# A change to a kernel

A Trainium2 kernel in Tile for eight cores. Each change is traced through the code before it is run; then its result is given, and at the end why.

## The inputs

From the reference program:

~~~python
D_MODEL = 1024
BATCH = 1
SEQ = 256
DEPTH = 1
HEAD_DIM = 64
NSA_HEADS = 8
NSA_KV_GROUPS = 2
NSA_REP = NSA_HEADS // NSA_KV_GROUPS
CMP_BLOCK = 32
CMP_STRIDE = 16
CMP_HIDDEN = 128
SLC_BLOCK = 64
SLC_TOP = 16
NSA_WINDOW = 512
NSA_QBLOCK = 64
FORCE_SCORE = 1.0e4
DIL_CONFIGS = ((128, 1), (512, 4), (2048, 16))
DIL_GROUPS = 3
DIL_HEADS_PER_GROUP = 4
DIL_HEADS = DIL_GROUPS * DIL_HEADS_PER_GROUP
DIL_QBLOCK = 128
D_FF = 2816
CONV_WIDTH = 3
RMS_EPS = 1e-6
NEG_INF = -1e30
D_IN = (NSA_HEADS * HEAD_DIM + 6 * NSA_KV_GROUPS * HEAD_DIM + 3 * NSA_HEADS
        + 3 * DIL_HEADS * HEAD_DIM + 2 * D_MODEL)
kernel_name = "hybrid_nsa_dilated_gated_merge"
_drawn_inputs = setup_float32
def setup_float32(seed: int = 0) -> dict:
    key = jax.random.key(0)
    ks = jax.random.split(key, 20)
    f = jnp.float32
    dh = HEAD_DIM
    def nrm(k, shape, scale):
        return jax.random.normal(k, shape, f) * scale
    return {
        "x": jax.random.normal(ks[0], (BATCH, SEQ, D_MODEL), f),
        "g_mix": 1.0 + nrm(ks[1], (DEPTH, D_MODEL), 0.01),
        "w_in": nrm(ks[2], (DEPTH, D_MODEL, D_IN), D_MODEL ** -0.5),
        "pe_cmp_k": nrm(ks[3], (DEPTH, CMP_BLOCK, dh), 0.1),
        "w_cmp_k1": nrm(ks[4], (DEPTH, CMP_BLOCK * dh, CMP_HIDDEN), (CMP_BLOCK * dh) ** -0.5),
        "w_cmp_k2": nrm(ks[5], (DEPTH, CMP_HIDDEN, dh), CMP_HIDDEN ** -0.5),
        "pe_cmp_v": nrm(ks[6], (DEPTH, CMP_BLOCK, dh), 0.1),
        "w_cmp_v1": nrm(ks[7], (DEPTH, CMP_BLOCK * dh, CMP_HIDDEN), (CMP_BLOCK * dh) ** -0.5),
        "w_cmp_v2": nrm(ks[8], (DEPTH, CMP_HIDDEN, dh), CMP_HIDDEN ** -0.5),
        "w_proj_nsa": nrm(ks[9], (DEPTH, NSA_HEADS * dh, D_MODEL), (NSA_HEADS * dh) ** -0.5),
        "w_proj_dil": nrm(ks[10], (DEPTH, DIL_HEADS_PER_GROUP * dh, D_MODEL), (DIL_HEADS_PER_GROUP * dh) ** -0.5),
        "w_out": nrm(ks[11], (DEPTH, D_MODEL, D_MODEL), D_MODEL ** -0.5),
        "g_ffn": 1.0 + nrm(ks[12], (DEPTH, D_MODEL), 0.01),
        "w_up": nrm(ks[13], (DEPTH, D_MODEL, 2 * D_FF), D_MODEL ** -0.5),
        "conv_w": nrm(ks[14], (DEPTH, CONV_WIDTH, D_FF), CONV_WIDTH ** -0.5),
        "conv_b": nrm(ks[15], (DEPTH, D_FF), 0.01),
        "w_down": nrm(ks[16], (DEPTH, D_FF, D_MODEL), D_FF ** -0.5),
        "g_final": 1.0 + nrm(ks[17], (D_MODEL,), 0.01),
    }
def setup_float32(seed=0):
    import zlib
    import numpy as np
    out = dict(_drawn_inputs(seed))
    spreads = {}
    factors = {'g_mix': 8.0,
     'pe_cmp_k': 8.0,
     'pe_cmp_v': 9.743,
     'g_ffn': 30.866,
     'conv_b': 41.613,
     'g_final': 33.064}
    for name, (base, spread) in spreads.items():
        noise = np.random.default_rng([zlib.crc32(name.encode()), seed]).standard_normal(out[name].shape)
        drawn = base * np.exp(spread * noise) if base else spread * noise
        out[name] = __import__('jax').numpy.asarray(drawn.astype(out[name].dtype))
    for name, factor in factors.items():
        out[name] = (out[name] * factor).astype(out[name].dtype)
    return out
def setup_inputs():
    return {k: jnp.asarray(v).astype(jnp.bfloat16) for k, v in setup_float32(0).items()}
~~~

## The kernel

This version passes the check below.

~~~python
import ml_dtypes
import numpy as np
import concourse.bass as bass
from concourse import mybir
BF = mybir.dt.bfloat16
FH = mybir.dt.float16
F32 = mybir.dt.float32
ACTF = mybir.ActivationFunctionType
ALU = mybir.AluOpType
AX = mybir.AxisListType
GROUPS = [list(range(8))]
BIG = 1.0e30
EPS = 1e-6
DIL = ((128, 1), (512, 4), (2048, 16))
DBASE = 1304
def input_shard_spec():
    ax = ("core_a", "core_b", "hbm")
    return {
        "w_cmp_k1": (None, ax[1:], None),
        "w_cmp_v1": (None, ax[1:], None),
        "pe_cmp_k": (None, ax[1:], None),
        "pe_cmp_v": (None, ax[1:], None),
        "w_proj_nsa": (None, None, ax),
        "w_proj_dil": (None, None, ax),
        "w_out": (None, None, ax),
        "g_ffn": (None, ax),
        "w_down": (None, None, ax),
        "g_final": (ax,),
        "conv_b": (None, ax),
        "conv_w": (None, None, ax),
    }
def _tables():
    q = np.arange(128)[:, None]
    k = np.arange(256)[None, :]
    d = 128 + q - k
    mc = np.where(d >= 0, d, BIG)
    md = np.zeros((2, 128, 3, 256))
    for s in range(2):
        d = 128 * s + q - k
        for g, (w, r) in enumerate(DIL):
            md[s, :, g] = np.where((d >= 0) & (d % r == 0) & (d <= w), d, BIG)
    mcmp = np.full((128, 2, 32), BIG)
    cval = np.zeros((128, 4))
    for i in range(2):
        for t in range(2):
            dd = 128 * t + q - (16 * np.arange(15)[None, :] + 31)
            mcmp[:, t, :15] = np.where(dd >= 0, dd, BIG)
            cval[:, 2 * i + t] = np.where(128 * t + q[:, 0] >= 31, 0.25, 0.0)
    tab = np.zeros((8, 128, 20), np.float32)
    dil_sl = (2.0 ** (-8.0 * np.arange(1, 13) / 12)).astype(np.float32).reshape(3, 4)
    for c in range(8):
        p = c // 2
        for i in range(2):
            tab[c, :, i] = -(2.0 ** -(2 * p + i + 1))
        for g in range(3):
            tab[c, :, 2 + g] = -dil_sl[g, p]
        tab[c, :, 8:12] = cval
        for j in range(4):
            tab[c, 32 * j:32 * j + 32, 13 + 2 * (j % 2) + j // 2] = 0.5
        tab[c, :, 12] = 0.125 if c < 3 else 1.0
    b = ml_dtypes.bfloat16
    return mc.astype(b), md.astype(b), mcmp.astype(b), tab
def kernel(tc, ins, outs):
    nc = tc.nc
    V, A, T, G, S = nc.vector, nc.scalar, nc.tensor, nc.gpsimd, nc.sync
    out = outs[0]
    mc_np, md_np, mcmp_np, tab_np = _tables()
    mc_d = nc.inline_tensor(mc_np, name="t_mc")
    md_d = nc.inline_tensor(md_np, name="t_md")
    mcmp_d = nc.inline_tensor(mcmp_np, name="t_mcmp")
    tab_d = nc.inline_tensor(tab_np, name="t_tab")
    idh_d = nc.inline_tensor(np.eye(128).astype(np.float16), name="t_idh")
    pid = S.partition_id()
    pp = pid // 2
    ss = pid % 2
    gg = pid // 4
    pid_pe = T.partition_id()
    ss_pe = pid_pe % 2
    pid_g = G.partition_id()
    ss_g = pid_g % 2
    pid_v = V.partition_id()
    gg_v = pid_v // 4
    ss_v = pid_v % 2
    coff_v = (pid_v % 4) * 8
    with tc.sbuf_pool(name="sb", bufs=1) as sb, tc.psum_pool(name="ps", bufs=1) as psp:
        def st(name, shape, dt=BF):
            return sb.tile(shape, dt, name=name)
        def ps(shape, dt=F32, tag="ps", bufs=5):
            return psp.tile(shape, dt, name=tag, tag=tag, bufs=bufs)
        def ld(name, shape, src, dt=BF, eng=S):
            t = st(name, shape, dt)
            eng.dma_start(out=t[:], in_=src)
            return t
        xin = ins["x"][0].rearrange("(t p) d -> p t d", p=128)
        win = ins["w_in"][0].rearrange("(p k) c -> p k c", p=128)
        x_sb = st("x_sb", [128, 2, 1024])
        S.dma_start(out=x_sb[:, 0, :], in_=xin[:, 0, :])
        A.dma_start(out=x_sb[:, 1, :], in_=xin[:, 1, :])
        eps = st("eps", [128, 1], F32)
        V.memset(eps[:], EPS)
        dmy = st("dmy", [128, 8], F32)
        A.activation(dmy[:, 0:1], eps[:], ACTF.Sqrt)
        idh = ld("idh", [128, 128], idh_d[:, :], FH, A)
        gmix_b = ld("gmix_b", [128, 8], ins["g_mix"][0].rearrange("(p k) -> p k", p=128), BF, A)
        wcb = st("wcb", [128, 8, 2, 64])
        S.dma_start(out=wcb[:, :, 0, :], in_=win[:, :, bass.ds(512 + gg * 64, 64)])
        S.dma_start(out=wcb[:, :, 1, :], in_=win[:, :, bass.ds(640 + gg * 64, 64)])
        tab = ld("tab", [128, 20], tab_d[bass.ds(pid, 1), :, :].rearrange("o p c -> (o p) c"), F32)
        wblk = st("wblk", [128, 8, 256])
        for h in range(2):
            S.dma_start(out=wblk[:, 4 * h:4 * h + 4, :], in_=win[:, 4 * h:4 * h + 4, bass.ds(DBASE + pid * 256, 256)])
        w1 = st("w1", [128, 8, 128])
        for kv, n in enumerate("kv"):
            S.dma_start(out=w1[64 * kv:64 * kv + 64, :, :], in_=ins[f"w_cmp_{n}1"][0].rearrange("(l d) c -> d l c", d=64))
        pe_b = st("pe_b", [8, 128])
        for kv, n in enumerate("kv"):
            S.dma_start(out=pe_b[:, 64 * kv:64 * kv + 64], in_=ins[f"pe_cmp_{n}"][0])
        wk = ld("wk", [128, 8, 64], win[:, :, bass.ds(768 + ss * 256 + gg * 64, 64)])
        wq = st("wq", [128, 8, 128])
        for h in range(2):
            S.dma_start(out=wq[:, 4 * h:4 * h + 4, :], in_=win[:, 4 * h:4 * h + 4, bass.ds(pp * 128, 128)])
        mc = ld("mc", [128, 256], mc_d[:, :])
        md = st("md", [128, 3, 256])
        S.dma_start(out=md[:], in_=md_d[bass.ds(ss, 1), :, :, :].rearrange("o p g k -> (o p) g k"))
        w2 = {n: ld("w2" + n, [128, 64], ins[f"w_cmp_{n}2"][0]) for n in "kv"}
        mcmp = ld("mcmp", [128, 2, 32], mcmp_d[:, :, :])
        def after(dma, what):
            tc.add_manual_dep(dma.ins, what.ins.name, mybir.DependencyInfo(mybir.DependencyClass.Sync, mybir.DependencyReason.DATA),
                              reason="late load")
        wvg = st("wvg", [128, 8, 134])
        wm = st("wm", [128, 8, 2, 128])
        cwr = st("cwr", [4, 352])
        wupA = [[st(f"wupA{h}{j}", [128, 4, 256]) for j in range(2)] for h in range(2)]
        wupB = [st(f"wupB{j}", [128, 8, 96]) for j in range(2)]
        wupi = ins["w_up"][0].rearrange("(k p) c -> p k c", p=128)
        def load_a(h, j):
            return S.dma_start(out=wupA[h][j][:], in_=wupi[:, 4 * h:4 * h + 4, bass.ds(2816 * j + pid * 352, 256)])
        def load_b(j):
            return S.dma_start(out=wupB[j][:], in_=wupi[:, :, bass.ds(2816 * j + 256 + pid * 352, 96)])
        wo = st("wo", [128, 8, 128])
        wo_src = ins["w_out"][0].rearrange("(p k) c -> p k c", p=128)
        def loads_mid(what):
            late = []
            def lda(t, src):
                late.append(S.dma_start(out=t, in_=src))
            lda(wvg[:, :, 128:134], win[:, :, bass.ds(1280 + pp * 6, 6)])
            lda(wvg[:, :, 0:64], win[:, :, bass.ds(896 + ss * 256 + gg * 64, 64)])
            lda(wvg[:, :, 64:128], win[:, :, bass.ds(DBASE + 2048 + pp * 64, 64)])
            for j in (1, 0):
                for h in range(2):
                    lda(wm[:, 4 * h:4 * h + 4, j, :], win[:, 4 * h:4 * h + 4, bass.ds(3608 + 1024 * j + pid * 128, 128)])
            wdl = st("wdl", [64, 4, 128])
            wna = st("wna", [128, 4, 128])
            gffn_b = st("gffn_b", [128, 1])
            lda(gffn_b[:], ins["g_ffn"][0].rearrange("(p o) -> p o", o=1))
            lda(cwr[0:3, :], ins["conv_w"][0])
            lda(cwr[3:4, :], ins["conv_b"][:, :])
            lda(wdl[:], ins["w_proj_dil"][0].rearrange("(k p) c -> p k c", p=64))
            lda(wna[:], ins["w_proj_nsa"][0].rearrange("(k p) c -> p k c", p=128))
            for h in range(2):
                lda(wo[:, 4 * h:4 * h + 4, :], wo_src[:, 4 * h:4 * h + 4, :])
            late.append(load_a(0, 0))
            for d in late:
                after(d, what)
            return wdl, wna, gffn_b
        GC = st("GC", [128, 8, 30], F32)
        GD = st("GD", [64, 8, 256], FH)
        G1b = st("G1b", [64, 8, 128])
        G1 = [st(f"G1_{t}", [128, 8, 128]) for t in range(2)]
        G2 = [st(f"G2_{t}", [128, 8, 128]) for t in range(2)]
        G3 = [st(f"G3_{t}", [128, 8, 128]) for t in range(2)]
        GS = st("GS", [128, 8, 2], F32)
        G4 = [st(f"G4_{i}", [128, 8, 256]) for i in range(2)] + [st(f"G4_{2 + t}", [128, 6, 128]) for t in range(2)]
        GF = [st(f"GF_{t}", [128, 8, 1], F32) for t in range(2)]
        G5 = [st(f"G5_{t}", [128, 8, 128]) for t in range(2)]
        every = [GC, GD, G1b, *G1, *G2, *G3, GS, *G4, *GF, *G5]
        with tc.collective(replica_groups=GROUPS, shared_outs=[e[:] for e in every], sems=len(every)) as cc:
            sems = iter(cc.sems)
            def gather(dst, payload):
                sem = next(sems)
                cc.remote_dma_broadcast_einops(dst[:], payload, remote_sem=sem, repeat="R p f -> S p R f")
                cc.wait_inc(sem, 16, acquire=[dst[:]])
            def gather_rows(dst, payload, k):
                sem = next(sems)
                cc.remote_dma_broadcast_einops(dst[:], payload, remote_sem=sem, repeat="R (a k) f -> S (R a) k f", sizes={"k": k})
                cc.wait_inc(sem, 16, acquire=[dst[:]])
            def a2a(dst, payload):
                sem = next(sems)
                cc.remote_dma_broadcast_einops(dst[:], payload, remote_sem=sem, rearrange="R P S F -> S P R F")
                cc.wait_inc(sem, 16, acquire=[dst[:]])
            def warm(n, src, w=256, tag="ps"):
                j = ps([128, 256], tag=tag, bufs=5 if tag == "ps" else 1)
                for _ in range(n):
                    T.matmul(j[:, 0:w], src[:, 0:128], src[:, 0:w], start=True, stop=True)
            E = mybir.EngineType
            ms = tc.manual_schedule(engines={E.PE, E.Activation, E.DVE, E.Pool})
            ms.__enter__()
            wrm = st("wrm", [128, 256])
            V.memset(wrm[:], 0.0)
            cl = st("cl", [128, 2])
            V.tensor_copy(cl[:, 0:1], wrm[:, bass.ds(coff_v, 1)])
            V.tensor_copy(cl[:, 1:2], wrm[:, bass.ds(gg_v, 1)])
            V.tensor_copy(cl[:, 0:1], wrm[:, bass.ds(ss_v, 1)])
            jd = ps([128, 64])
            T.matmul(jd[:], wrm[:, 0:128], wrm[:, bass.ds(ss_pe * 128, 64)], start=True, stop=True)
            gl = st("gl", [128, 1])
            G.tensor_copy(gl[:], wrm[:, bass.ds(ss_g, 1)])
            warm(13, wrm)
            nhalf = st("nhalf", [128, 2], F32)
            G.memset(nhalf[:], -0.5)
            gmix = st("gmix", [128, 8], F32)
            Vn = [st(f"Vn{t}", [128, 2, 192], FH) for t in range(2)]
            Vd = st("Vd", [128, 2, 2, 64], FH)
            hdk = st("hdk", [128, 32])
            hdv = st("hdv", [128, 4, 32])
            hdvf = st("hdvf", [128, 15], F32)
            ones = st("ones", [128, 128])
            onesh = st("onesh", [128, 128], FH)
            dg = st("dg", [128, 5, 128], FH)
            usb = st("usb", [128, 3, 258])
            z8 = st("z8", [128, 8], F32)
            junk_a = st("junk_a", [128, 2, 512])
            junk_v = st("junk_v", [128, 2, 512])
            sqa = st("sqa", [128, 2], F32)
            sqv = st("sqv", [128, 2], F32)
            sq = st("sq", [128, 2], F32)
            rs1 = st("rs1", [128, 2], F32)
            Drs = st("Drs", [128, 2, 128], FH)
            for t in range(2):
                A.activation(junk_a[:, t, :], x_sb[:, t, 0:512], ACTF.Square, scale=1.0 / 32, accum_out=sqa[:, t:t + 1])
                V.scalar_tensor_tensor(junk_v[:, t, :], x_sb[:, t, 512:1024], 1.0 / 1024, x_sb[:, t, 512:1024], ALU.mult, ALU.mult,
                                       accum_out=sqv[:, t:t + 1])
                V.scalar_tensor_tensor(sq[:, t:t + 1], sqv[:, t:t + 1], EPS, sqa[:, t:t + 1], ALU.add, ALU.add)
            rs0 = st("rs0", [128, 2], F32)
            for t in range(2):
                A.activation(rs0[:, t:t + 1], sq[:, t:t + 1], ACTF.Sqrt)
                V.reciprocal(rs1[:, t:t + 1], rs0[:, t:t + 1])
                V.tensor_scalar(Drs[:, t, :], idh[:], rs1[:, t:t + 1], None, ALU.mult)
            V.tensor_copy(gmix[:], gmix_b[:])
            hT = [st(f"hT{t}", [128, 8, 128], FH) for t in range(2)]
            for t in range(2):
                if t == 0:
                    pt = [ps([128, 5, 128], tag="sd", bufs=1), ps([128, 3, 128])]
                    dv = [(0, 5, pt[0])]
                else:
                    pt = [ps([128, 4, 128]), ps([128, 3, 128]), ps([128, 1, 128], tag="acc", bufs=1)]
                    dv = [(0, 4, pt[0]), (4, 5, pt[2])]
                nv = dv[-1][1]
                pk_ = [p_[:, k - a, :] for a, b, p_ in dv for k in range(a, b)] + [pt[1][:, k - nv, :] for k in range(nv, 8)]
                for k in (5, 0, 1, 6, 2, 3, 7, 4):
                    T.matmul(pk_[k], x_sb[:, t, k::8], Drs[:, t, :], start=True, stop=True, skip_group_check=True)
                for a, b, src in dv:
                    V.tensor_tensor(hT[t][:, a:b, :], src[:], gmix[:, a:b].rearrange("p (k o) -> p k o", o=1).to_broadcast([128, b - a, 128]), ALU.mult)
                for k in range(nv, 8):
                    A.activation(hT[t][:, k, :], pt[1][:, k - nv, :], ACTF.Copy, scale=gmix[:, k:k + 1])
            A.activation(dmy[:, 1:2], hT[1][:, 7, 0:1], ACTF.Exp, scale=0.0)
            for i in range(5):
                G.tensor_scalar(dg[:, i, :], idh[:], tab[:, i:i + 1], None, ALU.mult)
            G.memset(hdk[:], 0.0)
            G.memset(hdv[:], 0.0)
            G.memset(z8[:], 0.0)
            G.memset(usb[:, :, 0:2], 0.0)
            def proj(out_ap, w_of_k):
                for t in range(2):
                    for k in range(8):
                        T.matmul(out_ap[:, t * 128:(t + 1) * 128], w_of_k(k), hT[t][:, k, :], start=(t == 0 and k == 0),
                                 stop=(t == 1 and k == 7), skip_group_check=True)
            def projh(out_ap, w_of_k, t):
                for k in range(8):
                    T.matmul(out_ap, w_of_k(k), hT[t][:, k, :], start=(k == 0), stop=(k == 7))
            X = st("X", [128, 8, 15], FH)
            pc = ps([128, 272])
            proj(pc[:, 0:256], lambda k: wcb[:, k, :, :])
            payc = st("payc", [128, 30], F32)
            payd = st("payd", [64, 2, 2, 2, 256], FH)
            def hidden():
                for kv in range(2):
                    r = slice(64 * kv, 64 * kv + 64)
                    ph = ps([128, 15])
                    for l in range(8):
                        T.matmul(ph[:], w1[r, l, :], X[r, l, :], start=(l == 0), stop=(l == 7))
                    A.activation(payc[:, 15 * kv:15 * kv + 15], ph[:], ACTF.Copy)
                gather(GC, payc[:])
            def blk_mm(j):
                pb = [ps([128, 128]) for t in range(2)]
                for t in range(2):
                    projh(pb[t][:], lambda k: wblk[:, k, j * 128:(j + 1) * 128], t)
                return pb
            def blk_out(j, pb):
                last = None
                for hh in range(2):
                    r = slice(64 * hh, 64 * hh + 64)
                    s0, s1 = (pb[t][r, :].rearrange("p (o f) -> p o f", o=1).to_broadcast([64, 2, 128]) for t in range(2))
                    A.activation(payd[:, j, hh, :, 0:128], s0, ACTF.Copy, scale=tab[r, 12:13])
                    last = V.tensor_scalar(payd[:, j, hh, :, 128:256], s1, tab[r, 12:13], None, ALU.mult)
                return last
            pb = blk_mm(0)
            blk_out(0, pb)
            pe_ps = ps([128, 8])
            T.matmul(pe_ps[:], pe_b[:], idh[0:8, 0:8], start=True, stop=True)
            pe = st("pe", [128, 8], F32)
            V.tensor_copy(pe[:], pe_ps[:])
            V.tensor_tensor(X[:], pc[:, bass.ds(coff_v, 240)].rearrange("p (b l) -> p l b", l=16)[:, 0:8, :],
                            pe[:].rearrange("p (l o) -> p l o", o=1).to_broadcast([128, 8, 15]), ALU.add)
            pb = blk_mm(1)
            gate = blk_out(1, pb)
            hidden()
            a2a(GD, payd[:].rearrange("p a b c f -> p (a b c) f"))
            wdl, wna, gffn_b = loads_mid(gate)
            for t in range(2):
                G.memset(Vn[t][:, 0, :], 0.0)
            G.memset(ones[:], 1.0 / 1024)
            G.memset(onesh[:], 1.0)
            sps = [None, None]
            def bias(t):
                n = 128 * (t + 1)
                sps[t] = ps([128, 2, n])
                for i in range(2):
                    T.matmul(sps[t][:, i, :], dg[:, i, :], mc[:, 256 - n:256], start=(i == 0), stop=False, skip_group_check=True)
            D = [st(f"D{t}", [128, 2, 128], FH) for t in range(2)]
            Q = [st(f"Q{t}", [64, 2, 128], FH) for t in range(2)]
            kT = [st(f"kT{t}", [64, 128], FH) for t in range(2)]
            nm = [st(f"nm{t}", [128, 2], F32) for t in range(2)]
            P = [st(f"P{t}", [128, 2, 128 * (t + 1)], FH) for t in range(2)]
            l = [st(f"l{t}", [128, 2], F32) for t in range(2)]
            r = [st(f"r{t}", [128, 2], F32) for t in range(2)]
            def k_proj(t):
                pk = ps([64, 128])
                projh(pk[:], lambda k: wk[:, k, :], t)
                A.activation(kT[t][:], pk[:], ACTF.Copy)
            def q_mm(t):
                pq = ps([128, 128])
                projh(pq[:], lambda k: wq[:, k, :], t)
                return pq
            def q_out(t, pq):
                for i in range(2):
                    A.activation(Q[t][:, i, :], pq[64 * i:64 * i + 64, :], ACTF.Copy, scale=0.125)
            def score(t):
                for i in range(2):
                    for b in range(t + 1):
                        T.matmul(sps[t][:, i, b * 128:(b + 1) * 128], Q[t][:, i, :], kT[b][:], start=False, stop=(b == t), skip_group_check=True)
            def pexp(t, i):
                A.activation(P[t][:, i, :], sps[t][:, i, :], ACTF.Exp, bias=nm[t][:, i:i + 1], accum_out=l[t][:, i:i + 1])
            k_proj(0)
            pq = q_mm(0)
            bias(0)
            q_out(0, pq)
            z = st("z", [128, 2, 15], F32)
            z2 = st("z2", [128, 2, 15], F32)
            V.tensor_reduce(z[:], GC[:, bass.ds(gg_v * 4, 4), :].rearrange("p r (a b) -> p a b r", a=2), AX.X, ALU.add)
            k_proj(1)
            score(0)
            V.tensor_tensor(z2[:], z[:], z[:], ALU.mult)
            V.tensor_scalar(z2[:], z2[:], 0.044715, 1.0, ALU.mult, ALU.add)
            V.tensor_reduce(nm[0][:], sps[0][:], AX.X, ALU.max, negate=True)
            V.tensor_tensor(z2[:], z2[:], z[:], ALU.mult)
            sd = ps([128, 3, 256], tag="sd", bufs=1)
            for g in range(3):
                T.matmul(sd[:, g, :], dg[:, 2 + g, :], md[:, g, :], start=(g != 1), stop=False, skip_group_check=True)
            for g in range(3):
                T.matmul(sd[:, g, :], GD[:, g, bass.ds(ss_pe * 128, 128)], GD[:, 3 + g, :], start=False, stop=True, skip_group_check=True)
            pexp(0, 0)
            A.activation(z2[:], z2[:], ACTF.Tanh, scale=0.7978845608028654)
            pexp(0, 1)
            nmd = st("nmd", [128, 1], F32)
            V.tensor_reduce(nmd[:], sd[:], AX.XY, ALU.max, negate=True)
            V.scalar_tensor_tensor(hdk[:, 0:15], z2[:, 0, :], 1.0, z[:, 0, :], ALU.add, ALU.mult)
            G.tensor_tensor(hdvf[:], z2[:, 1, :], z[:, 1, :], ALU.mult)
            G.tensor_tensor(hdvf[:], hdvf[:], z[:, 1, :], ALU.add)
            G.tensor_copy(hdv[:, :, 0:15], hdvf[:].rearrange("p (o f) -> p o f", o=1).to_broadcast([128, 4, 15]))
            pq = q_mm(1)
            bias(1)
            q_out(1, pq)
            pvt = ps([128, 2, 2, 64], FH)
            for b in range(2):
                for g in range(2):
                    T.transpose(pvt[:, b, g, :], GD[:, 6 + g, b * 128:(b + 1) * 128], idh[0:64, 0:64])
            sc = ps([128, 4, 32])
            for j in range(4):
                T.matmul(sc[:, j, :], dg[:, j // 2, :], mcmp[:, j % 2, :], start=(j == 0), stop=False, skip_group_check=True)
            score(1)
            V.tensor_reduce(nm[1][:], sps[1][:], AX.X, ALU.max, negate=True)
            Pd = st("Pd", [128, 3, 256], FH)
            ld_ = st("ld_", [128, 1], F32)
            A.activation(Pd[:], sd[:], ACTF.Exp, bias=nmd[:], accum_out=ld_[:])
            A.activation(Vd[:], pvt[:], ACTF.Copy)
            pkv = ps([128, 96])
            pkc = pkv[0:64, 0:32]
            pvc = pkv[:, 32:96]
            T.matmul(pkc, w2["k"][:], hdk[:], start=True, stop=True, skip_group_check=True)
            T.matmul(pvc, hdv[:].rearrange("p a b -> p (a b)"), w2["v"][:], start=True, stop=True, skip_group_check=True)
            kcT = st("kcT", [64, 32], FH)
            V.tensor_scalar(kcT[:], pkc, 0.5, None, ALU.mult)
            V.reciprocal(ld_[:], ld_[:])
            V.reciprocal(r[0][:], l[0][:])
            Dd = st("Dd", [128, 128], FH)
            V.tensor_scalar(Dd[:], idh[:], ld_[:], None, ALU.mult)
            pvs = []
            def pv_mm(t):
                pv = ps([128, 134])
                pvs.append(pv)
                for k in range(8):
                    T.matmul(pv[:], hT[t][:, k, :], wvg[:, k, :], start=(k == 0), stop=(k == 7))
            def pv_out(t):
                A.activation(Vn[t][:, :, 64:128], pvs[t][:, 0:128].rearrange("p (a b) -> p a b", a=2), ACTF.Copy)
            pv_mm(0)
            for j in range(4):
                T.matmul(sc[:, j, :], Q[j % 2][:, j // 2, :], kcT[:], start=False, stop=True, skip_group_check=True)
            pv_mm(1)
            mcx = st("mcx", [128, 4], F32)
            sc_s = st("sc_s", [128, 4, 32], F32)
            sc_e = st("sc_e", [128, 4, 32], F32)
            V.tensor_reduce(mcx[:], sc[:], AX.X, ALU.max)
            tg = [st(f"tg{t}", [128, 6], F32) for t in range(2)]
            gw = [st(f"gw{t}", [128, 2], F32) for t in range(2)]
            gcm = st("gcm", [128, 2, 2], F32)
            pexp(1, 0)
            A.activation(tg[0][:], pvs[0][:, 128:134], ACTF.Tanh, scale=0.5)
            pexp(1, 1)
            A.activation(tg[1][:], pvs[1][:, 128:134], ACTF.Tanh, scale=0.5)
            V.tensor_tensor(sc_s[:], sc[:], mcx[:].rearrange("p (a o) -> p a o", o=1).to_broadcast([128, 4, 32]), ALU.subtract)
            vc_s = st("vc_s", [128, 64])
            A.activation(vc_s[:], pvc, ACTF.Copy)
            A.activation(sc_e[:], sc_s[:], ACTF.Exp)
            PT = [st(f"PT{t}", [128, 2, 128 * (t + 1)], FH) for t in range(2)]
            def gate_w(t, eng, off):
                eng.tensor_scalar(gw[t][:], tg[t][:, bass.ds(1 + off, 4)][:, 0:4:3], 1.0, 0.5, ALU.add, ALU.mult)
            def gate_c(t):
                V.scalar_tensor_tensor(gcm[:, :, t], tg[t][:, 0:6:3], 1.0, tab[:, 8 + t:12:2], ALU.add, ALU.mult)
            def nsa_d(t, i, eng):
                eng.tensor_scalar(D[t][:, i, :], idh[:], r[t][:, i:i + 1], gw[t][:, i:i + 1], ALU.mult, ALU.mult)
            gate_w(0, G, ss_g)
            nsa_d(0, 0, G)
            nsa_d(0, 1, G)
            gate_c(0)
            V.reciprocal(r[1][:], l[1][:])
            gate_w(1, V, ss_v)
            gate_c(1)
            VC = st("VC", [128, 2, 2, 64])
            G.tensor_tensor(VC[:], vc_s[:].rearrange("p (a b c) -> p a b c", a=1, b=1).to_broadcast([128, 2, 2, 64]),
                            tab[:, 13:17].rearrange("p (a b c) -> p a b c", a=2, b=2).to_broadcast([128, 2, 2, 64]), ALU.mult)
            pps = {}
            def nsa_p(t):
                pps[t] = ps([128, 2, 128]) if t == 0 else ps([128, 4, 128], tag="sd", bufs=1)
                for i in range(2):
                    for b in range(t + 1):
                        T.matmul(pps[t][:, i * (t + 1) + b, :], P[t][:, i, b * 128:(b + 1) * 128], D[t][:, i, :],
                                 start=True, stop=True, skip_group_check=True)
            def nsa_pv(t):
                for i in range(2):
                    for b in range(t + 1):
                        T.matmul(O_ps[t][:], Vn[b][:, 0, 64 - 64 * i:192 - 64 * i],
                                 PT[t][:, i, b * 128:(b + 1) * 128], start=(i == 0 and b == 0), stop=False, skip_group_check=True)
            sg = st("sg", [128, 2, 256], F32)
            pzs = {}
            def merge_mm(j, ts=(0, 1), ks=range(8)):
                if j not in pzs:
                    pzs[j] = ps([128, 256])
                for t in ts:
                    for k in ks:
                        T.matmul(pzs[j][:, t * 128:(t + 1) * 128], wm[:, k, j, :], hT[t][:, k, :], start=(t == 0 and k == 0),
                                 stop=(t == 1 and k == 7), skip_group_check=True)
                return pzs[j]
            def merge_act(j, pz):
                A.activation(sg[:, j, :], pz[:], ACTF.Tanh, scale=0.5)
                G.tensor_scalar(sg[:, j, :], sg[:, j, :], 1.0, 0.5, ALU.add, ALU.mult)
            ppd = [ps([128, 256]), ps([128, 256]), ps([128, 256], tag="acc", bufs=1)]
            for g in (0, 2, 1):
                for b in range(2):
                    T.matmul(ppd[g][:, b * 128:(b + 1) * 128], Pd[:, g, b * 128:(b + 1) * 128], Dd[:], start=True, stop=True,
                             skip_group_check=True)
            PTd = [st(f"PTd{g}", [128, 2, 128], FH) for g in range(3)]
            lc = st("lc", [128, 4], F32)
            Pc = st("Pc", [128, 4, 32], FH)
            nsa_d(1, 0, V)
            V.tensor_reduce(lc[:], sc_e[:], AX.X, ALU.add)
            nsa_d(1, 1, V)
            V.reciprocal(lc[:], lc[:])
            pv_out(0)
            A.activation(PTd[2][:].rearrange("p a b -> p (a b)"), ppd[2][:], ACTF.Copy)
            merge_mm(1, (0,))
            A.activation(PTd[1][:].rearrange("p a b -> p (a b)"), ppd[1][:], ACTF.Copy)
            V.tensor_copy(PTd[0][:].rearrange("p a b -> p (a b)"), ppd[0][:])
            V.tensor_tensor(lc[:], lc[:], gcm[:].rearrange("p a b -> p (a b)"), ALU.mult)
            V.tensor_tensor(Pc[:], sc_e[:], lc[:].rearrange("p (a o) -> p a o", o=1).to_broadcast([128, 4, 32]), ALU.mult)
            nsa_p(0)
            nsa_p(1)
            pv_out(1)
            A.activation(PT[0][:], pps[0][:], ACTF.Copy)
            A.activation(PT[1][:].rearrange("p i (b q) -> p (i b) q", b=2), pps[1][:], ACTF.Copy)
            Od = ps([64, 128])
            for n, g in enumerate((1, 0, 2)):
                for b in range(2):
                    T.matmul(Od[:], Vd[:, b, g, :] if g < 2 else Vn[b][:, 1, 64:128], PTd[g][:, b, :], start=(n == 0 and b == 0), stop=(n == 2 and b == 1))
            pay1b = st("pay1b", [64, 128])
            A.activation(pay1b[:], Od[:], ACTF.Copy)
            gather(G1b, pay1b[:])
            O_ps = [ps([128, 128], tag="acc", bufs=1), ps([128, 128])]
            ptc = ps([128, 128], FH)
            T.transpose(ptc[:], Pc[:].rearrange("p a b -> p (a b)"), idh[:])
            PTc = st("PTc", [128, 128], FH)
            V.tensor_copy(PTc[:], ptc[:])
            nsa_pv(0)
            nsa_pv(1)
            merge_mm(1, (1,), range(3))
            for t in range(2):
                T.matmul(O_ps[t][:], VC[:, t, :, :], PTc[:], start=False, stop=True, skip_group_check=True)
            pay1 = [st(f"pay1_{t}", [128, 128]) for t in range(2)]
            V.tensor_copy(pay1[0][:], O_ps[0][:])
            gather(G1[0], pay1[0][:])
            gate = A.activation(pay1[1][:], O_ps[1][:], ACTF.Copy)
            gather(G1[1], pay1[1][:])
            pz1 = merge_mm(1, (1,), range(3, 8))
            merge_act(1, pz1)
            pz0 = merge_mm(0)
            merge_act(0, pz0)
            A.activation(dmy[:, 2:3], sg[:, 0, 0:1], ACTF.Gelu_apprx_tanh)
            after(load_a(1, 0), gate)
            after(load_a(0, 1), gate)
            gffn = st("gffn", [128, 1], F32)
            G.tensor_copy(gffn[:], gffn_b[:])
            mb = st("mb", [128, 256], F32)
            ma = st("ma", [128, 256], F32)
            mixed = [st(f"mixed{t}", [128, 128]) for t in range(2)]
            for t in range(2):
                h = slice(t * 128, t * 128 + 128)
                yb = ps([128, 128])
                for R in range(4):
                    T.matmul(yb[:], wdl[:, R, :], G1b[:, 2 * R + t, :], start=(R == 0), stop=(R == 3))
                V.tensor_tensor(mb[:, h], yb[:], sg[:, 1, h], ALU.mult)
            for t in range(2):
                h = slice(t * 128, t * 128 + 128)
                ya = ps([128, 128])
                for R in range(8):
                    T.matmul(ya[:], wna[:, R // 2, :], G1[t][:, R, :], start=(R == 0), stop=(R == 7))
                V.tensor_tensor(ma[:, h], ya[:], sg[:, 0, h], ALU.mult)
                gate2 = V.tensor_tensor(mixed[t][:], ma[:, h], mb[:, h], ALU.add)
                gather_rows(G2[t], mixed[t][:], 8)
            after(load_a(1, 1), gate2)
            pcw = ps([128, 3, 4])
            for i in range(3):
                src = cwr[:, 0:256].rearrange("q (c two) -> q two c", two=2)[:, i, :] if i < 2 else cwr[:, 256:352]
                T.matmul(pcw[0:(128, 128, 96)[i], i, :], src, idh[0:4, 0:4], start=True, stop=True, skip_group_check=True)
            cw = st("cw", [128, 3, 4], F32)
            V.tensor_copy(cw[:, 0:2, :], pcw[:, 0:2, :])
            V.tensor_copy(cw[0:96, 2, :], pcw[0:96, 2, :])
            cdg = st("cdg", [128, 9, 128])
            for j in range(9):
                np_ = 128 if j < 6 else 96
                V.tensor_scalar(cdg[0:np_, j, :], idh[0:np_, :], cw[0:np_, j // 3, j % 3:j % 3 + 1], None, ALU.mult)
            x1p = [ps([128, 128]) for t in range(2)]
            for t in range(2):
                T.matmul(x1p[t][:], x_sb[:, t, bass.ds(pid_pe * 128, 128)], idh[:], start=True, stop=False, skip_group_check=True)
            warm(10, mixed[0], 128)
            pay3 = [st(f"pay3{t}", [128, 128]) for t in range(2)]
            sq1 = st("sq1", [128, 256])
            x1T = st("x1T", [128, 256])
            psq = ps([128, 2])
            pays = st("pays", [128, 2], F32)
            for t in range(2):
                for R in range(8):
                    T.matmul(x1p[t][:], wo[:, R, :], G2[t][:, R, :], start=False, stop=(R == 7), skip_group_check=True)
                A.activation(pay3[t][:], x1p[t][:], ACTF.Copy, scale=gffn[:])
                gather(G3[t], pay3[t][:])
                A.activation(sq1[:, t * 128:(t + 1) * 128], x1p[t][:], ACTF.Square)
            warm(9, mixed[1], 128)
            for t in range(2):
                T.matmul(psq[:, t:t + 1], sq1[:, t * 128:(t + 1) * 128], ones[:, 0:1], start=True, stop=True)
                V.tensor_copy(x1T[:, t * 128:(t + 1) * 128], x1p[t][:])
            gate = V.tensor_scalar(pays[:], psq[:], EPS / 8, None, ALU.add)
            gather(GS, pays[:])
            y = [ps([128, 128], tag="acc", bufs=1), ps([128, 128], tag="sd", bufs=1)]
            for t in range(2):
                T.matmul(y[t][:], x1T[:, t * 128:(t + 1) * 128], idh[:], start=True, stop=False, skip_group_check=True)
            warm(3, pay3[0], 128)
            wdn = st("wdn", [128, 8, 2, 128])
            wdn2 = st("wdn2", [128, 6, 128])
            wdni = ins["w_down"][0].rearrange("(r f) c -> r f c", r=8)
            for j in range(2):
                after(load_b(j), gate)
            for h in range(4):
                after(S.dma_start(out=wdn[:, 2 * h:2 * h + 2, 0:2, :], in_=wdni[2 * h:2 * h + 2, 0:256, :].rearrange("r (p i) c -> p r i c", i=2)), gate)
            for r in range(8):
                after(S.dma_start(out=wdn2[16 * r:16 * r + 16, :, :], in_=wdni[r, 256:352, :].rearrange("(a k) c -> a k c", k=6)), gate)
            gf = st("gf", [128, 128])
            after(S.dma_start(out=gf[:], in_=ins["g_final"].rearrange("(o c) -> o c", o=1).to_broadcast([128, 128])), gate)
            s2 = st("s2", [128, 2], F32)
            s2i = st("s2i", [128, 2], F32)
            V.tensor_reduce(s2[:], GS[:].rearrange("p r t -> p t r"), AX.X, ALU.add)
            G.tensor_tensor(s2i[:], s2[:], nhalf[:], ALU.pow)
            D2 = st("D2", [128, 2, 128], FH)
            for t in range(2):
                V.tensor_scalar(D2[:, t, :], idh[:], s2i[:, t:t + 1], None, ALU.mult)
            rb_ps = ps([128, 256])
            Rb = st("Rb", [128, 256], F32)
            def wsl(i, k, j):
                if i < 2:
                    return wupA[k // 4][j][:, k % 4, :].rearrange("p (c two) -> p two c", two=2)[:, i, :]
                return wupB[j][:, k, :]
            M = (128, 128, 96)
            up, gp, cp = {}, {}, {}
            def mm3(o, i, j, ts=(0, 1), own=False):
                for t in ts:
                    for k in range(8):
                        T.matmul(o[:M[i], t * 128:(t + 1) * 128], wsl(i, k, j), G3[t][:, k, :],
                                 start=((own or t == 0) and k == 0), stop=((own or t == 1) and k == 7), skip_group_check=True)
            def do_u(i):
                V.tensor_tensor(usb[:M[i], i, 2:258], up[i][:M[i], :], Rb[:M[i], :], ALU.mult)
            def do_conv(i):
                cp[i] = ps([128, 256])
                m = M[i]
                for j in range(3):
                    T.matmul(cp[i][:m, :], cdg[:m, 3 * i + j, :m], usb[:m, i, j:j + 256], start=(j == 0), stop=(j == 2))
            ge = [st(f"ge{i}", [128, 256], F32) for i in range(3)]
            gr = [st(f"gr{i}", [128, 256], F32) for i in range(3)]
            act = [st(f"act{i}", [128, 256]) for i in range(3)]
            def do_gr(i, h=slice(0, 256)):
                V.tensor_tensor(gr[i][:M[i], h], gp[i][:M[i], h], Rb[:M[i], h], ALU.mult)
            def do_act(i, h=slice(0, 256)):
                m = M[i]
                A.activation(ge[i][:m, h], cp[i][:m, h], ACTF.Gelu_apprx_tanh, bias=cw[:m, i, 3:4])
                V.tensor_tensor(act[i][:m, h], gr[i][:m, h], ge[i][:m, h], ALU.mult)
            def act_v(i):
                do_gr(i)
                do_act(i)
                gather(G4[i], act[i][:])
            up[0] = ps([128, 256])
            up[1] = ps([128, 256])
            for t in range(2):
                mm3(up[0], 0, 0, (t,))
                mm3(up[1], 1, 0, (t,))
            for t in range(2):
                T.matmul(rb_ps[:, t * 128:(t + 1) * 128], onesh[:], D2[:, t, :], start=True, stop=True)
            V.tensor_copy(Rb[:], rb_ps[:])
            do_u(0)
            do_u(1)
            gp[0] = ps([128, 256])
            mm3(gp[0], 0, 1)
            do_conv(0)
            act_v(0)
            gp[1] = ps([128, 256])
            mm3(gp[1], 1, 1)
            do_conv(1)
            act_v(1)
            up[2] = ps([128, 256])
            mm3(up[2], 2, 0)
            do_u(2)
            gpt = [ps([128, 256]) for t in range(2)]
            for t in range(2):
                h = slice(t * 128, t * 128 + 128)
                mm3(gpt[t], 2, 1, (t,), own=True)
                if t == 0:
                    do_conv(2)
                gp[2] = gpt[t]
                if t == 0:
                    do_gr(2, h)
                    do_act(2, h)
                    h1 = slice(128, 256)
                    A.activation(ge[2][:96, h1], cp[2][:96, h1], ACTF.Gelu_apprx_tanh, bias=cw[:96, 2, 3:4])
                    V.tensor_tensor(gr[2][:96, h1], ge[2][:96, h1], Rb[:96, h1], ALU.mult)
                else:
                    V.tensor_tensor(act[2][:96, h], gp[2][:96, h], gr[2][:96, h], ALU.mult)
                gather_rows(G4[2 + t], act[2][:96, h], 6)
            A.activation(dmy[0:96, 4:5], ge[2][0:96, 255:256], ACTF.Sqrt, scale=0.0, bias=eps[0:96, :])
            mm = []
            for i in range(2):
                for R in range(8):
                    for t in range(2):
                        mm.append((y[t][:], G4[i][:, R, t * 128:(t + 1) * 128], wdn[:, R, i, :]))
            for t in range(2):
                for R in range(6):
                    mm.append((y[t][:], G4[2 + t][:, R, :], wdn2[:, R, :]))
            for n, (o, a, b) in enumerate(mm):
                T.matmul(o, a, b, start=False, stop=(n in (len(mm) - 7, len(mm) - 1)), skip_group_check=True)
            pf = st("pf", [128, 2], F32)
            j5 = st("j5", [128, 2, 128])
            pay5 = st("pay5", [128, 2, 128])
            fin = st("fin", [128, 2, 1024])
            sf = st("sf", [128, 4], F32)
            sr = st("sr", [128, 2], F32)
            j8 = st("j8", [128, 2, 8], F32)
            for t in range(2):
                A.activation(j5[:, t, :], y[t][:], ACTF.Square, scale=1.0 / 32, accum_out=pf[:, t:t + 1])
                V.tensor_tensor(pay5[:, t, :], y[t][:], gf[:], ALU.mult)
                gather(GF[t], pf[:, t:t + 1])
                gather(G5[t], pay5[:, t, :])
            def fnorm(t):
                V.scalar_tensor_tensor(j8[:, t, :], GF[t][:, :, 0], EPS / 8, z8[:], ALU.add, ALU.add, accum_out=sf[:, 2 * t:2 * t + 1])
                A.activation(sf[:, 2 * t + 1:2 * t + 2], sf[:, 2 * t:2 * t + 1], ACTF.Sqrt)
            def fout(t, h):
                c = slice(512 * h, 512 * h + 512)
                V.tensor_scalar(fin[:, t, c].rearrange("p (r c) -> p r c", r=4), G5[t][:, 4 * h:4 * h + 4, :], sr[:, t:t + 1], None, ALU.mult)
                S.dma_start(out=out[0, t * 128:(t + 1) * 128, c], in_=fin[:, t, c])
            fnorm(0)
            V.reciprocal(sr[:, 0:1], sf[:, 1:2])
            fout(0, 0)
            fnorm(1)
            fout(0, 1)
            V.reciprocal(sr[:, 1:2], sf[:, 3:4])
            fout(1, 0)
            fout(1, 1)
            ms.__exit__(None, None, None)
~~~

## The check

Each version is built for the chip and then run in the instruction-level simulator with its race detector on. The run must end, and the outputs must be finite and agree with the reference within bounds. A version can fail by a data race, a semaphore race, a deadlock, NaN or inf, wrong values, a read of memory that it has not written, or a refusal by the build. The simulator fills memory that was never written with NaN and refuses most reads of bytes that still belong to an earlier tile. Tile gives a tile its slot at its first write; tiles of one tag take their slots in the order in which the code first writes them, while other ready work may be reordered; a deadlock over slots is found when the kernel is built.

## Change 1, to the kernel above

~~~diff
--- before.py
+++ after.py
@@ -219,20 +219,20 @@
             dg = st("dg", [128, 5, 128], FH)
             usb = st("usb", [128, 3, 258])
             z8 = st("z8", [128, 8], F32)
-            junk_a = st("junk_a", [128, 2, 512])
-            junk_v = st("junk_v", [128, 2, 512])
+            junk_a = st("junk_a", [128, 640])
+            junk_v = st("junk_v", [128, 512])
             sqa = st("sqa", [128, 2], F32)
             sqv = st("sqv", [128, 2], F32)
             sq = st("sq", [128, 2], F32)
             rs1 = st("rs1", [128, 2], F32)
             Drs = st("Drs", [128, 2, 128], FH)
-            for t in range(2):
-                A.activation(junk_a[:, t, :], x_sb[:, t, 0:512], ACTF.Square, scale=1.0 / 32, accum_out=sqa[:, t:t + 1])
-                V.scalar_tensor_tensor(junk_v[:, t, :], x_sb[:, t, 512:1024], 1.0 / 1024, x_sb[:, t, 512:1024], ALU.mult, ALU.mult,
+            rs0 = st("rs0", [128, 2], F32)
+            for t in range(2):
+                n = (512, 640)[t]
+                A.activation(junk_a[:, 0:n], x_sb[:, t, 0:n], ACTF.Square, scale=1.0 / 32, accum_out=sqa[:, t:t + 1])
+                V.scalar_tensor_tensor(junk_v[:, 0:1024 - n], x_sb[:, t, n:1024], 1.0 / 1024, x_sb[:, t, n:1024], ALU.mult, ALU.mult,
                                        accum_out=sqv[:, t:t + 1])
                 V.scalar_tensor_tensor(sq[:, t:t + 1], sqv[:, t:t + 1], EPS, sqa[:, t:t + 1], ALU.add, ALU.add)
-            rs0 = st("rs0", [128, 2], F32)
-            for t in range(2):
                 A.activation(rs0[:, t:t + 1], sq[:, t:t + 1], ACTF.Sqrt)
                 V.reciprocal(rs1[:, t:t + 1], rs0[:, t:t + 1])
                 V.tensor_scalar(Drs[:, t, :], idh[:], rs1[:, t:t + 1], None, ALU.mult)
@@ -270,7 +270,12 @@
                     T.matmul(out_ap, w_of_k(k), hT[t][:, k, :], start=(k == 0), stop=(k == 7))
             X = st("X", [128, 8, 15], FH)
             pc = ps([128, 272])
-            proj(pc[:, 0:256], lambda k: wcb[:, k, :, :])
+            pb0 = [ps([128, 128]) for t in range(2)]
+            for t in range(2):
+                for k in range(8):
+                    T.matmul(pc[:, t * 128:(t + 1) * 128], wcb[:, k, :, :], hT[t][:, k, :], start=(t == 0 and k == 0),
+                             stop=(t == 1 and k == 7), skip_group_check=True)
+                projh(pb0[t][:], lambda k: wblk[:, k, 0:128], t)
             payc = st("payc", [128, 30], F32)
             payd = st("payd", [64, 2, 2, 2, 256], FH)
             def hidden():
@@ -294,8 +299,7 @@
                     A.activation(payd[:, j, hh, :, 0:128], s0, ACTF.Copy, scale=tab[r, 12:13])
                     last = V.tensor_scalar(payd[:, j, hh, :, 128:256], s1, tab[r, 12:13], None, ALU.mult)
                 return last
-            pb = blk_mm(0)
-            blk_out(0, pb)
+            blk_out(0, pb0)
             pe_ps = ps([128, 8])
             T.matmul(pe_ps[:], pe_b[:], idh[0:8, 0:8], start=True, stop=True)
             pe = st("pe", [128, 8], F32)
@@ -502,7 +506,6 @@
             V.tensor_copy(PTc[:], ptc[:])
             nsa_pv(0)
             nsa_pv(1)
-            merge_mm(1, (1,), range(3))
             for t in range(2):
                 T.matmul(O_ps[t][:], VC[:, t, :, :], PTc[:], start=False, stop=True, skip_group_check=True)
             pay1 = [st(f"pay1_{t}", [128, 128]) for t in range(2)]
@@ -510,7 +513,7 @@
             gather(G1[0], pay1[0][:])
             gate = A.activation(pay1[1][:], O_ps[1][:], ACTF.Copy)
             gather(G1[1], pay1[1][:])
-            pz1 = merge_mm(1, (1,), range(3, 8))
+            pz1 = merge_mm(1, (1,))
             merge_act(1, pz1)
             pz0 = merge_mm(0)
             merge_act(0, pz0)
@@ -580,8 +583,8 @@
                 after(load_b(j), gate)
             for h in range(4):
                 after(S.dma_start(out=wdn[:, 2 * h:2 * h + 2, 0:2, :], in_=wdni[2 * h:2 * h + 2, 0:256, :].rearrange("r (p i) c -> p r i c", i=2)), gate)
-            for r in range(8):
-                after(S.dma_start(out=wdn2[16 * r:16 * r + 16, :, :], in_=wdni[r, 256:352, :].rearrange("(a k) c -> a k c", k=6)), gate)
+            after(S.dma_start(out=wdn2[:].rearrange("(r a) k c -> r a (k c)", r=8),
+                              in_=wdni[:, 256:352, :].rearrange("r (a k) c -> r a (k c)", k=6)), gate)
             gf = st("gf", [128, 128])
             after(S.dma_start(out=gf[:], in_=ins["g_final"].rearrange("(o c) -> o c", o=1).to_broadcast([128, 128])), gate)
             s2 = st("s2", [128, 2], F32)
@@ -662,16 +665,16 @@
                     V.tensor_tensor(act[2][:96, h], gp[2][:96, h], gr[2][:96, h], ALU.mult)
                 gather_rows(G4[2 + t], act[2][:96, h], 6)
             A.activation(dmy[0:96, 4:5], ge[2][0:96, 255:256], ACTF.Sqrt, scale=0.0, bias=eps[0:96, :])
-            mm = []
-            for i in range(2):
-                for R in range(8):
-                    for t in range(2):
-                        mm.append((y[t][:], G4[i][:, R, t * 128:(t + 1) * 128], wdn[:, R, i, :]))
-            for t in range(2):
-                for R in range(6):
-                    mm.append((y[t][:], G4[2 + t][:, R, :], wdn2[:, R, :]))
-            for n, (o, a, b) in enumerate(mm):
-                T.matmul(o, a, b, start=False, stop=(n in (len(mm) - 7, len(mm) - 1)), skip_group_check=True)
+            def ymm(t, i, R):
+                if i < 2:
+                    return (t, G4[i][:, R, t * 128:(t + 1) * 128], wdn[:, R, i, :])
+                return (t, G4[2 + t][:, R, :], wdn2[:, R, :])
+            mm = [ymm(0, 0, R) for R in range(8)] + [ymm(1, 0, R) for R in range(8)] + [ymm(0, 1, R) for R in range(8)]
+            mm += [ymm(1, 1, R) for R in range(2)] + [ymm(0, 2, R) for R in range(6)]
+            mm += [ymm(1, 1, R) for R in range(2, 8)] + [ymm(1, 2, R) for R in range(6)]
+            last = {t: max(n for n, m in enumerate(mm) if m[0] == t) for t in range(2)}
+            for n, (t, a, b) in enumerate(mm):
+                T.matmul(y[t][:], a, b, start=False, stop=(n == last[t]), skip_group_check=True)
             pf = st("pf", [128, 2], F32)
             j5 = st("j5", [128, 2, 128])
             pay5 = st("pay5", [128, 2, 128])
~~~

### Trace

1. The diff, hunk by hunk.
 - `junk_a` goes from [128, 2, 512] to [128, 640] and `junk_v` to [128, 512]. `rs0` is created earlier, and the square and `Sqrt` loops merge, with split n = 512, then 640.
 - `proj(pc…)` is replaced by a loop that interleaves `pc` with `pb0[t]`, tag "ps". `blk_mm(0)` goes, and `blk_out(0, pb0)` reads the new tiles.
 - `merge_mm(1, (1,), range(3))` goes, and the later call now does all eight k.
 - Eight DMAs into `wdn2` become one, with a split partition axis.
 - The final 44 matmuls into `y[0]` (tag "acc") and `y[1]` (tag "sd") are reordered.

2. Statistics loop: is every column counted once? At t=0, ScalarE takes 0:512 and VectorE takes 512:1024. At t=1, ScalarE takes 0:640 and VectorE takes 640:1024, which is 384 columns into `junk_v[:, 0:384]`. ScalarE scales by (1/32)² = 1/1024, the same as VectorE's factor. Both sums cover 1024 columns, and EPS enters once. Values agree.

3. Reuse of the junk rows: t=1 overwrites `junk_a[:, 0:640]` after t=0 wrote 0:512. Nobody reads it, both writes are on ScalarE, and Tile tracks the write-after-write. `junk_v` is the same on VectorE.

4. Can the merged loop lock? ScalarE order is Square0, Sqrt0, Square1, Sqrt1. VectorE order is junk0, sq0, reciprocal0, Drs0, junk1, and so on. Sqrt0 needs sq0, which needs Square0. Reciprocal0 needs Sqrt0. Each need points to something earlier in the code, and nothing in trip 0 needs trip 1. No cycle. `rs0` is written by Sqrt before the reciprocal reads it, and `idh` is loaded above.

5. Interleaved `pc` and `pb0`: does one group's start clear the other's bits? The Trainium skill on PSUM says that a first matmul clears the bits of its own 2 KiB bank over the quadrants written. `pc` is 272 fp32, so one bank. `pb0[0]` and `pb0[1]` each take a padded bank of their own. At t=0, k=0 `pc` starts. At t=1, k=0 it has start=False on columns 128:256, whose bits are clear, so it overwrites, and k=1..7 add. Each `projh` starts in its own bank and stops at k=7. Sound.

6. Slots of "ps", five of them. The order of first writes is `jd`, the warm tile, `pt[1]` of t=0, two tiles of t=1, then `pc`, `pb0[0]`, `pb0[1]`, `pe_ps`, then two of `blk_mm(1)`. The sixth tile, `pc`, needs an early slot whose matmuls are done. `pb0[0]` and `pb0[1]` take the next two, the second of which waits for `hT[0]` evacuation, already queued on ScalarE ahead. When `blk_mm(1)` wants two slots, the holders are `pc`, `pb0[0]`, `pb0[1]` and `pe_ps`. `blk_out(0, pb0)` frees the pair, and its work needs only `pb0` and `tab`. `X` is issued on VectorE before `blk_mm(1)`'s outputs, so `pc` is freed too. The tile sequence pc, pb, pb, pe_ps equals the old one, so slot pressure is unchanged.

7. `blk_out(0, pb0)`: `pb0[t][r, :]` is [64, 128] broadcast to two copies, as `pb` was. Columns `wblk[:, k, 0:128]` equal j=0 of `blk_mm`. Every half of `payd` that the all-to-all sends is written.

8. Merge: `merge_mm(1, (0,))` opens `pzs[1]` with start at t=0, k=0 and leaves it live. The later call finds it in `pzs` and issues t=1, k=0..7, stop at k=7. That is eight matmuls, where 3 + 5 ran before. `merge_act(1, pz1)` still follows. The removed block held no first write and no wait needed elsewhere.

9. `wdn2` values: the old loop set `wdn2[16r+a, k, c] = wdni[r, 256+6a+k, c]`. In the new form the source is r step 352·128 = 45056, a step 768, run 768; the destination is r step 16 rows, a step one row, run 768. First: r=0, a=0, partition 0. Middle: r=3, a=5, partition 53, source row 256+30. Last: r=7, a=15, partition 127, source rows 346..351. Shapes are [8, 16, 768] on both sides, and the logical content is identical.

10. Does the split partition axis survive? The Trainium skill on DMA warns that an SBUF-side pattern whose later dim steps whole partitions mis-addresses, since the partition comes from dim 0 only. Written literally, dim 1 (`a`) steps one row. Here, though, r and a stay in order: 16 steps of one row make exactly one r step, so both dims fold into one dim of 128 partitions with step one row. The skill's example `(k p) f -> p k f` permutes and cannot fold. Whether the fold happens before descriptors form is not printed. If not, most of `wdn2` would stay unwritten and the last matmuls would read NaN. This stays the open risk.

11. Final matmuls: y0 gets 8 + 8 + 6 = 22 and y1 gets 8 + 2 + 6 + 6 = 22, so 44, as before. R runs 0..7 for i=0 and 1, with y1's i=1 split into 0..1 and 2..7. `ymm(t, 2, R)` pairs `G4[2+t]` with `wdn2[:, R, :]`, R 0..5. `last[0]` is index 31 (24 + 2 + 6 − 1) and `last[1]` is 43. Both accumulators were opened by the `x1T` matmul with start=True in separate banks, so start=False adds.

12. Early reading of `y[0]`: ScalarE's Square may run after index 31 while PE writes `y[1]`. "acc" and "sd" are different banks, so no collision. PE now waits on `G4[2]` before finishing `G4[1]`, but every `G4` send comes from ScalarE and VectorE work issued before these matmuls and needs none of them. No cross-core cycle.

13. Weighing: the compute hunks keep sums, groups, slots and slot order. The riskiest new access is the single `wdn2` DMA; step 9 shows that its logical walk is one uniform run of 128 partitions, equal to the old eight. The forecast is a pass, with a residual chance that the unfolded pattern leaves `wdn2` partly unwritten.

Verdict before the run: it passes the check (chance of passing: 69 in 100).

### Result

The version read memory that it had not written, or went out of bounds.

~~~text
concourse.bass_interp.WorkerFailure: Worker process crashed during simulation: 1 (exit code 1), 2 (exit code 1), 3 (exit code 1), 4 (exit code 1), 5 (exit code 1), 6 (exit code 1), 7 (exit code 1), 8 (exit code 1)
Worker 1 raised ValueError: wdn2_805: access pattern [[12288, 8], [1, 12288]] at element offset 0, with 2-byte elements, spans bytes [0, 24576) of each partition, counted from the tensor's first byte there, but the tensor's bytes there are [0, 1536). On trn2 a run past the end does not wrap into the next partition: it lands on whatever is allocated after the tensor in the same one. Keep the access inside the tensor, or allocate one tensor that covers the whole range
(The other workers' errors are in this exception's `raised`, and on stderr.)
~~~

## Trying a fix

Step 10 named this fault: in `wdn2_805`, `[12288, 8]` steps 16 partitions, and `[1, 12288]` runs 24576 bytes where a partition has 1536. The repair must keep partitions in dim 0; the source's uneven row step rules out one merged 128-row dim on the source, and here each `r` gets its own slice.

~~~diff
--- before.py
+++ after.py
@@ -584,6 +584,6 @@
             for h in range(4):
                 after(S.dma_start(out=wdn[:, 2 * h:2 * h + 2, 0:2, :], in_=wdni[2 * h:2 * h + 2, 0:256, :].rearrange("r (p i) c -> p r i c", i=2)), gate)
-            after(S.dma_start(out=wdn2[:].rearrange("(r a) k c -> r a (k c)", r=8),
-                              in_=wdni[:, 256:352, :].rearrange("r (a k) c -> r a (k c)", k=6)), gate)
+            for r in range(8):
+                after(S.dma_start(out=wdn2[16 * r:16 * r + 16, :, :], in_=wdni[r, 256:352, :].rearrange("(a k) c -> a k c", k=6)), gate)
             gf = st("gf", [128, 128])
             after(S.dma_start(out=gf[:], in_=ins["g_final"].rearrange("(o c) -> o c", o=1).to_broadcast([128, 128])), gate)
~~~

Each of the eight DMAs writes 16 partitions of 768 elements, exactly 1536 bytes apiece, and together they fill all 128 partitions as in the passing kernel. No tile or space is added. The merged statistics loop, the interleaved `pc` and `pb0`, and the reordered `y` matmuls stay; the crash may have hidden a race among them, but their sums, banks and slot order hold in the trace, so a pass is likely. Chance of passing: 93 in 100.

The patched version passed the check.

The run confirms that the eight sliced DMAs cure the refused access and that the other hunks of the change pass together with them; no hunk was tested alone, and the patched version was not run on a chip. The patch adds no order beyond what the kernel had before the change. It gives up one part of the change, the single DMA into `wdn2`. The printed code shows no other plain DMA with a split SBUF partition axis to mend.

## Why change 1 failed

The deciding rule is in the Trainium skill on DMA: the partition comes from dim 0 only, and later dims step inside that partition's row. Before the change each slice `wdn2[16 * r:16 * r + 16, :, :]` kept its partitions in dim 0. A chip would be harmed too: the skill reports such a pattern, measured on trn2, as writing unrelated SBUF bytes. That `wdn2` would then be left partly unfilled is likely, but not run.

The trace in hindsight. Step 10 met the right place and cited the right rule, then set it aside: "both dims fold into one dim of 128 partitions with step one row". It granted that whether the fold happens is not printed, yet step 13 leaned on it when it called the walk "one uniform run of 128 partitions". That holds for the flat SBUF side only.

Step 9's own numbers speak against it on the source side only. The source steps 45056 per r, while 16·768 is 12288, so r and `a` cannot fold on the source. What can fold on both sides is `a` with the 768-element run, which is the fold that the message shows.

The claim that `(k p) f -> p k f` "permutes and cannot fold" does not clear the new view either: the rule is against any later dim that steps whole partitions, whatever the order.

Step 10's fallback named NaN in the last matmuls; the simulator refused the access itself. Steps 9 and 11 are right about logical content, which does not settle addressing. The patched version passed, so no second fault was hidden behind this one in the check.

To carry over. When several DMAs are merged into one by splitting the SBUF side's partition axis, write out its [step, count] list: only dim 0 may step partitions, even where the split dims stay in order. Do not rely on a hoped-for fold of the split partition dims.
